# A change to a kernel

A Trainium2 kernel in Tile for eight cores. Each change is traced through the code before it is run; then its result is given, and at the end why.

## The inputs

From the reference program:

~~~python
D_MODEL = 1024
BATCH = 1
SEQ = 1024
DEPTH = 2
GRID_W = 64
CTX_LEN = 256
N_MIXERS = 2
HEAD_DIM = 64
N_HEADS = D_MODEL // HEAD_DIM
A_KV_HEADS = 4
A_GROUPS = N_HEADS // A_KV_HEADS
A_WINDOW = 128
A_BLOCK = 128
A_INNER = N_HEADS * HEAD_DIM
A_KV_DIM = A_KV_HEADS * HEAD_DIM
A_IN_DIM = 2 * A_INNER + 2 * A_KV_DIM
B_KH_MAX = 8
B_KW = 16
B_QW = 16
B_REG_W = 2 * B_KW
B_INNER = N_HEADS * HEAD_DIM
B_IN_DIM = 4 * B_INNER
ROPE_BASE = 10000.0
LN_EPS = 1e-5
NEG_INF = -1e30
DEEPNORM_ALPHA = (2.0 * DEPTH) ** 0.25
DEEPNORM_BETA = (8.0 * DEPTH) ** -0.25
N_LAYERS_A = (DEPTH + 1) // 2
N_LAYERS_B = DEPTH // 2
kernel_name = "hybrid_window_gqa_neighbourhood_diffusion_trunk"
_drawn_inputs = setup_float32
def setup_float32(seed: int = 0) -> dict:
    key = jax.random.key(0)
    ks = jax.random.split(key, 14)
    f32 = jnp.float32
    d = D_MODEL
    return {
        "x": jax.random.normal(ks[0], (BATCH, SEQ, d), f32),
        "c": jax.random.normal(ks[1], (BATCH, d), f32),
        "ctx": jax.random.normal(ks[2], (BATCH, CTX_LEN, d), f32),
        "c_ctx": jax.random.normal(ks[3], (d,), f32),
        "w_ada": jax.random.normal(ks[4], (DEPTH, d, 3 * d), f32) * d ** -0.5,
        "b_ada": 0.01 * jax.random.normal(ks[5], (DEPTH, 3 * d), f32),
        "ln_g": 1.0 + 0.05 * jax.random.normal(ks[6], (DEPTH, d), f32),
        "ln_b": 0.02 * jax.random.normal(ks[7], (DEPTH, d), f32),
        "a_w_in": jax.random.normal(ks[8], (N_LAYERS_A, d, A_IN_DIM), f32) * d ** -0.5,
        "a_w_out": jax.random.normal(ks[9], (N_LAYERS_A, A_INNER, d), f32) * (A_INNER ** -0.5 * DEEPNORM_BETA),
        "a_sink": 0.5 * jax.random.normal(ks[10], (N_LAYERS_A, N_HEADS), f32),
        "b_w_in": jax.random.normal(ks[11], (N_LAYERS_B, d, B_IN_DIM), f32) * d ** -0.5,
        "b_w_out": jax.random.normal(ks[12], (N_LAYERS_B, B_INNER, d), f32) * (B_INNER ** -0.5 * DEEPNORM_BETA),
        "b_rel_bias": 0.5 * jax.random.normal(ks[13], (N_LAYERS_B, N_HEADS, 2 * B_KH_MAX - 1, 2 * B_KW - 1), f32),
    }
def setup_float32(seed=0):
    import zlib
    import numpy as np
    out = dict(_drawn_inputs(seed))
    spreads = {}
    factors = {'b_ada': 8.0, 'a_sink': 34.269, 'b_rel_bias': 4.999, 'ctx': 2.826}
    for name, (base, spread) in spreads.items():
        noise = np.random.default_rng([zlib.crc32(name.encode()), seed]).standard_normal(out[name].shape)
        drawn = base * np.exp(spread * noise) if base else spread * noise
        out[name] = __import__('jax').numpy.asarray(drawn.astype(out[name].dtype))
    for name, factor in factors.items():
        out[name] = (out[name] * factor).astype(out[name].dtype)
    return out
def setup_inputs():
    return {k: jnp.asarray(v).astype(jnp.bfloat16) for k, v in setup_float32(0).items()}
~~~

## The kernel

This version passes the check below. Parts that the changes do not touch are left out, as marked.

~~~python
import math
import ml_dtypes
import numpy as np
import concourse.bass as bass
from concourse.libnrt import get_dma_mask_from_physical, logical_to_physical_core_id
from concourse.replica_groups import CoreAddress
from concourse import mybir
BF = mybir.dt.bfloat16
F32 = mybir.dt.float32
ACT = mybir.ActivationFunctionType
ALU = mybir.AluOpType
NPBF = ml_dtypes.bfloat16
GROUPS = [list(range(8))]
ALPHA = (2.0 * 2) ** 0.25
EPS = 1e-5
CORES = ("core_a", "core_b", "hbm")
CS = (0, 8, 24, 32)
TYPE = (0, 1, 1, 2)
OFF = (0, -8, -16)
NEG = -1e30
def input_shard_spec():
    return {
        "w_ada": (None, None, CORES),
        "b_ada": (None, CORES),
        "b_rel_bias": (None, CORES, None, None),
    }
def rope_tables():
    t = np.arange(1024)
    inv = 10000.0 ** (-np.arange(16) / 16.0)
    ang = np.zeros((64, 1024))
    for d in range(64):
        pos = (t // 64) if d < 32 else (t % 64)
        ang[d] = pos * inv[d % 16]
    ang = np.concatenate([ang, ang], 0)
    return np.cos(ang).astype(NPBF), np.sin(ang).astype(NPBF)
def rope_perm():
    m = np.zeros((128, 128), np.float32)
    for base in range(0, 128, 32):
        for i in range(16):
            m[base + 16 + i, base + i] = -1.0
            m[base + i, base + 16 + i] = 1.0
    return m.astype(NPBF)
def halo_masks():
    kl = np.arange(128)[:, None]
    ql = np.arange(128)[None, :]
    out = np.zeros((2, 128, 2, 128), np.float32)
    out[0, :, 0, :] = kl <= ql
    out[1, :, 1, :] = ql <= kl
    return out.astype(NPBF)
UNITS = ((0, 0, 8, 0, 0), (1, 0, 8, 1, 0), (3, 8, 8, 2, 0), (2, 8, 8, 3, 0), (2, 4, 4, 4, 0), (1, 8, 4, 4, 64))
def nb_masks():
    out = np.zeros((128, 3, 5, 128), np.float32)
    for t, n in ((0, 0), (1, 1), (2, 3)):
        for g, r0, nr, u, col0 in UNITS:
            for r in range(r0, r0 + nr):
                rs = min(max(r - 4, 0), 8)
                for qc in range(16):
                    c = 16 * n + qc
                    cq = min(max(c - 8, 0), 48)
                    for i in range(4):
                        kr = 4 * g + i
                        for kc in range(32):
                            keyc = CS[n] + kc
                            ok = rs <= kr < rs + 8 and cq <= keyc < cq + 16
                            out[i * 32 + kc, t, u, col0 + (r - r0) * 16 + qc] = 0.0 if ok else NEG
    return out.astype(NPBF)
def ap_of(t, off, dims):
    base = t[:] if not isinstance(t, bass.AP) else t
    return bass.AP(base.tensor, base.offset + off, [list(base.ap[0])] + [list(d) for d in dims])
def kernel(tc, ins, outs):
    nc = tc.nc
    PE, V, S, G = nc.tensor, nc.vector, nc.scalar, nc.gpsimd
    SY = nc.sync
    c_ident = nc.inline_tensor(np.eye(128, dtype=np.float32).astype(NPBF), name="c_ident")
    c_perm = nc.inline_tensor(rope_perm(), name="c_perm")
    cosn, sinn = rope_tables()
    c_cos = nc.inline_tensor(cosn, name="c_cos")
    c_sin = nc.inline_tensor(sinn, name="c_sin")
    c_mask = nc.inline_tensor(nb_masks().reshape(128, 1920), name="c_mask")
    c_halo = nc.inline_tensor(halo_masks().reshape(256, 256), name="c_halo")
    scr = nc.dram_tensor("scr_bias", (2, 640), BF)
    pid = SY.partition_id()
    kvh = pid // 2
    def ld(out, in_):
        return tc.keep_in_program_order(SY.dma_start(out=out, in_=in_))
    half = pid % 2
    with tc.sbuf_pool(name="sb", bufs=1) as sb, tc.psum_pool(name="ps", bufs=1) as ps:
        with tc.block(schedule_with_timeline_sim=True):
            def mm2(name="mm"):
                return ps.tile([128, 2, 512], F32, name=name, tag="mm", bufs=2)
            def pj(name="pj"):
                return ps.tile([128, 512], F32, name=name, tag="pj", bufs=3)
            def tp(name="tp"):
                return ps.tile([128, 1024], BF, name=name, tag="tp", bufs=1)
            cin = sb.tile([16, 128], BF, name="cin")
            ld(out=cin[0:8, :], in_=ins["c"][0, :].rearrange("(k p) -> k p", p=128))
            ld(out=cin[8:16, :], in_=ins["c_ctx"][:].rearrange("(k p) -> k p", p=128))
            ident = sb.tile([128, 128], BF, name="ident")
            ld(out=ident[:], in_=c_ident[:, :])
            wada = [sb.tile([128, 8, 384], BF, name=f"wada{i}", tag=f"wada{i}") for i in range(2)]
            ld(out=wada[0][:], in_=ins["w_ada"][0].rearrange("(k p) n -> p k n", p=128))
            oth = sb.tile([38, 128], BF, name="oth")
            ld(out=oth[0:6, :], in_=ins["b_ada"].rearrange("l (j p) -> (l j) p", p=128))
            xrt = sb.tile([128, 7, 1024], BF, name="xrt", tag="big1")
            wa = sb.tile([128, 8, 704], BF, name="wa", tag="wa")
            awin = ins["a_w_in"][0].rearrange("(k p) n -> p k n", p=128)
            def ldx(s, src):
                ld(out=xrt[:, s, :], in_=src)
            ld(out=wa[:, :, 0:64], in_=awin[:, :, bass.ds(kvh * 64 + 1024, 64)])
            for s in range(4):
                ldx(s, ins["x"][0, bass.ds(half * 512 + s * 128, 128), :])
            ct = sb.tile([16, 128], F32, name="ct")
            S.activation(ct[:], cin[:], ACT.Tanh, scale=0.5)
            csl = sb.tile([16, 128], BF, name="csl")
            V.scalar_tensor_tensor(csl[:], ct[:], 1.0, cin[:], ALU.add, ALU.mult)
            cp = tp("cp")
            PE.transpose(cp[:, 0:16], csl[:], ident[0:16, 0:16])
            cT = sb.tile([128, 2, 8], BF, name="cT")
            V.tensor_scalar(cT[:], cp[:, 0:16].rearrange("p (v k) -> p v k", v=2), 0.5, None, ALU.mult)
            cp2 = tp("cp2")
            PE.transpose(cp2[:, 0:6], oth[0:6, :], ident[0:6, 0:6])
            bada = sb.tile([128, 2, 3], F32, name="bada")
            V.tensor_copy(bada[:], cp2[:, 0:6].rearrange("p (l j) -> p l j", l=2))
            ma = [sb.tile([128, 8, 6], F32, name=f"ma{i}") for i in range(2)]
            ml = [sb.tile([128, 3, 2], F32, name=f"ml{i}") for i in range(2)]
            def ada(i):
                mp = pj("mp")
                for j in range(3):
                    for k in range(8):
                        PE.matmul(mp[:, 2 * j:2 * j + 2], wada[i][:, k, 128 * j:128 * j + 128], cT[:, :, k], start=(k == 0), stop=(k == 7))
                V.tensor_tensor(ml[i][:], mp[:, 0:6].rearrange("p (j v) -> p j v", j=3), bada[:, i, :].unsqueeze(2).to_broadcast([128, 3, 2]), ALU.add)
                with tc.collective(replica_groups=GROUPS, shared_outs=[ma[i][:]], sems=1) as cc:
                    inc = cc.remote_dma_broadcast_einops(ma[i][:], ml[i][:].rearrange("p j v -> p (j v)"), remote_sem=cc.sems[0], repeat="R p f -> S p R f")
                    cc.wait_inc(cc.sems[0], inc, acquire=[ma[i][:]])
                m = ma[i][:].rearrange("p r (j v) -> p (r j) v", v=2)
                return [m[:, 8 * j:8 * j + 8, :] for j in range(3)]
            shiftA, scaleA, gateA = ada(0)
            V.tensor_copy(wa[0:1, 0, 128:129], ml[0][0:1, 0, 0:1])
            ld(out=wa[:, :, 128:384], in_=awin[:, :, bass.ds(kvh * 256, 256)])
            perm = sb.tile([128, 128], BF, name="perm")
            ld(out=perm[:], in_=c_perm[:, :])
            cos = sb.tile([128, 640], BF, name="cos", tag="s_cos")
            sin = sb.tile([128, 640], BF, name="sin", tag="s_sin")
            for t_, c_ in ((cos, c_cos), (sin, c_sin)):
                ld(out=t_[:, 0:512], in_=c_[:, bass.ds(half * 512, 512)])
                ld(out=t_[:, 512:640], in_=c_[:, bass.ds(512 - half * 128, 128)])
            ldx(4, ins["ctx"][0, bass.ds(half * 128, 128), :])
            ldx(5, ins["ctx"][0, bass.ds(128 - half * 128, 128), :])
            ld(out=wada[1][:], in_=ins["w_ada"][1].rearrange("(k p) n -> p k n", p=128))
            ldx(6, ins["x"][0, bass.ds(512 - half * 128, 128), :])
            ld(out=wa[:, :, 640:704], in_=awin[:, :, bass.ds(kvh * 64 + 1280, 64)])
            ld(out=wa[:, :, 384:640], in_=awin[:, :, bass.ds(kvh * 256 + 1536, 256)])
            bz = sb.tile([2, 640], BF, name="bz")
            V.memset(bz[:], 0.0)
            ld(out=bz[:, 64:529], in_=ins["b_rel_bias"][0].rearrange("h a b -> h (a b)"))
            hm = sb.tile([128, 2, 128], BF, name="hm")
            ld(out=hm[:].rearrange("p a n -> p (a n)"), in_=c_halo[bass.ds(half * 128, 128), :])
            sink = sb.tile([128, 4], BF, name="sink")
            ld(out=sink[:], in_=ins["a_sink"][0:1, bass.ds(kvh * 4, 4)].to_broadcast([128, 4]))
            ld(out=oth[6:22, :], in_=ins["ln_g"].rearrange("l (k p) -> (l k) p", p=128))
            ld(out=oth[22:38, :], in_=ins["ln_b"].rearrange("l (k p) -> (l k) p", p=128))
            ld(out=scr[:, :], in_=bz[:])
            woa = sb.tile([128, 8, 1024], BF, name="woa", tag="woa")
            ld(out=woa[:], in_=ins["a_w_out"][0].rearrange("(k p) n -> p k n", p=128))
            def late_loads():
                mask = sb.tile([128, 3, 5, 128], BF, name="mask", tag="s_mask")
                V.tensor_scalar(mask[0:1, 0, 0, 0:1], ml[1][0:1, 0, 0:1], 0.0, None, ALU.mult)
                ld(out=mask[:], in_=c_mask[:, :].rearrange("p (t q n) -> p t q n", t=3, q=5))
                TT = sb.tile([128, 2, 376], BF, name="TT")
# ... lines 170 to 174 left out
                xo = sb.tile([128, 1024], BF, name="xo", tag="s_xo")
                ld(out=xo[0:64, :], in_=ins["x"][0, bass.ds(pid * 64, 64), :])
                ld(out=xo[64:128, :], in_=ins["x"][0, bass.ds(pid * 64 + 512, 64), :])
                co = sb.tile([32, 1024], BF, name="co")
                ld(out=co[0:16, :], in_=ins["ctx"][0, bass.ds(pid * 16, 16), :])
                ld(out=co[16:32, :], in_=ins["ctx"][0, bass.ds(pid * 16 + 128, 16), :])
                wb = sb.tile([128, 8, 512], BF, name="wb")
                bwin = ins["b_w_in"][0].rearrange("(k p) n -> p k n", p=128)
                for s in range(4):
                    ld(out=wb[:, :, s * 128:(s + 1) * 128], in_=bwin[:, :, bass.ds(pid * 128 + s * 1024, 128)])
                wob = sb.tile([128, 8, 1024], BF, name="wob")
                ld(out=wob[:], in_=ins["b_w_out"][0].rearrange("(k p) n -> p k n", p=128))
                return mask, TT, xo, co, wb, wob
            G.tensor_copy(wa[:, :, 64:128], wa[:, :, 0:64])
            xT = sb.tile([128, 8, 896], BF, name="xT", tag="big2")
            onep = sb.tile([128, 8, 2], F32, name="onep")
            shb = sb.tile([128, 8, 2], BF, name="shb")
            wv = [sb.tile([128, 8, 704], BF, name=f"wv{v}", tag=f"wv{v}") for v in range(2)]
            bq = sb.tile([128, 5, 2], F32, name="bq")
            bqs = sb.tile([128, 5, 2], F32, name="bqs")
            bv = sb.tile([128, 2, 64], F32, name="bv")
            qT = sb.tile([128, 2, 640], BF, name="qT", tag="s_qT")
            kT = sb.tile([128, 896], BF, name="kT", tag="s_kT")
            gs = sb.tile([128, 2, 640], BF, name="gs", tag="s_gs")
            va = sb.tile([128, 7, 65], BF, name="va")
            G.memset(va[:, :, 64:65], 1.0)
            qraw = sb.tile([128, 2, 512], BF, name="qraw", tag="s_qraw")
            kraw = sb.tile([128, 640], BF, name="kraw", tag="s_kraw")
            es = sb.tile([128, 4], F32, name="es")
            pcx = [sb.tile([128, 2, 2, 640], BF, name=f"pc{c}", tag=f"pc{c}") for c in range(2)]
            platt = sb.tile([128, 4, 2, 2, 384], BF, name="platt", tag="pl")
            plat = [platt[:, j] for j in range(4)]
            phl = sb.tile([128, 2, 2, 256], BF, name="phl")
            NX = 162
            oT = sb.tile([128, 8, NX], BF, name="oT", tag="s_oT")
            G.memset(oT[:, :, 160:162], 0.0)
            oTv = oT[:, :, 0:160].rearrange("p s (c n) -> p c s n", c=2)
            EB = sb.tile([128, 5, 2, 4, 128], BF, name="EB", tag="wv1")
            def warm(n, mov):
                w = mm2("warm")
                for _ in range(n):
                    PE.matmul(w[:, 0, :], ident[:], mov, start=True, stop=True)
            def xtr(b, eng, pool=None):
                t = tp("xt") if pool is None else ps.tile([128, 1024], BF, name="xt", tag="pj", bufs=3)
                for k in range(8):
                    PE.transpose(t[:, k * 128:(k + 1) * 128], xrt[:, b, k * 128:(k + 1) * 128], ident[:])
                def ev():
                    dst = xT[:, :, b * 128:(b + 1) * 128]
                    src = t[:].rearrange("p (k n) -> p k n", k=8)
                    if eng is S:
                        S.copy(dst, src)
                    else:
                        V.tensor_copy(dst, src)
                return ev
            def mod0(lo, hi, ks=8):
                for k in range(ks, 8):
                    S.activation(wv[0][:, k, lo:hi], wa[:, k, lo:hi], ACT.Copy, scale=onep[:, k, 0:1])
                for k in range(ks):
                    V.tensor_scalar(wv[0][:, k, lo:hi], wa[:, k, lo:hi], onep[:, k, 0:1], None, ALU.mult)
            def mod1(lo, hi):
                G.tensor_tensor(wv[1][:, :, lo:hi], wa[:, :, lo:hi], onep[:, :, 1:2].to_broadcast([128, 8, hi - lo]), ALU.mult)
            def bias(j0, j1):
                bp = pj("bp")
                for j in range(j0, j1):
                    for k in range(8):
                        PE.matmul(bp[:, 2 * j:2 * j + 2], wa[:, k, 128 * j:128 * j + 128], shb[:, k, :], start=(k == 0), stop=(k == 7))
                V.tensor_copy(bq[:, j0:j1, :], bp[:, 2 * j0:2 * j1].rearrange("p (j v) -> p j v", v=2))
                if j0 > 0:
                    V.tensor_scalar(bqs[:, j0:j1, :], bq[:, j0:j1, :], 0.125 if j0 == 1 else 0.5, None, ALU.mult)
            def bias_v():
                bvp = pj("bvp")
                for v in range(2):
                    for k in range(8):
                        PE.matmul(bvp[:, v * 64:v * 64 + 64], shb[:, k, v:v + 1].to_broadcast([128, 128]), wa[:, k, 640:704], start=(k == 0), stop=(k == 7))
                V.tensor_copy(bv[:], bvp[:, 0:128].rearrange("p (v n) -> p v n", v=2))
            def proj(j, o, n, v):
                p = pj()
                for k in range(8):
                    PE.matmul(p[:, 0:n], wv[v][:, k, 128 * j:128 * j + 128], xT[:, k, o:o + n], start=(k == 0), stop=(k == 7))
                return p
            def rope_mm(raw, n):
                rp = pj("rp")
                PE.matmul(rp[:, 0:n], perm[:], raw, start=True, stop=True)
                return rp
            def rope_dve(dst, raw, rp, co_, n):
                t2 = sb.tile([128, 512], BF, name="t2", tag="t2", bufs=2)
                V.tensor_tensor(t2[:, 0:n], raw, cos[:, co_:co_ + n], ALU.mult)
                t1 = sb.tile([128, 512], BF, name="t1", tag="t1", bufs=2)
                V.tensor_tensor(t1[:, 0:n], rp[:, 0:n], sin[:, co_:co_ + n], ALU.mult)
                V.tensor_tensor(dst, t1[:, 0:n], t2[:, 0:n], ALU.add)
            def vproj(s0, ns, v):
                vp = pj("vp")
                for b in range(ns):
                    for k in range(8):
                        PE.matmul(vp[:, b * 64:b * 64 + 64], xT[:, k, (s0 + b) * 128:(s0 + b + 1) * 128], wv[v][:, k, 640:704], start=(k == 0), stop=(k == 7))
                V.tensor_tensor(va[:, s0:s0 + ns, 0:64], vp[:, 0:ns * 64].rearrange("p (b n) -> p b n", b=ns),
                                bv[:, v:v + 1, :].to_broadcast([128, ns, 64]), ALU.add)
            def qctx(c):
                p = proj(1 + c, 512, 128, 1)
                S.activation(qT[:, c, 512:640], p[:, 0:128], ACT.Identity, bias=bqs[:, 1 + c, 1:2], scale=0.125)
            def gproj(o, n, v, c, later=False):
                p = proj(3 + c, o, n, v)
                th = sb.tile([128, 512], BF, name="th", tag="th", bufs=2)
                hb = sb.tile([128, 512], BF, name="hb", tag="hb", bufs=2)
                S.activation(th[:, 0:n], p[:, 0:n], ACT.Tanh, bias=bqs[:, 3 + c, v:v + 1], scale=0.5)
                V.tensor_scalar(hb[:, 0:n], p[:, 0:n], bq[:, 3 + c, v:v + 1], 0.5, ALU.add, ALU.mult)
                fin = lambda: V.scalar_tensor_tensor(gs[:, c, o:o + n], th[:, 0:n], 1.0, hb[:, 0:n], ALU.add, ALU.mult)
                if later:
                    return fin
                fin()
            def sc(m, col, j, c, q0, n):
                for r in range(2):
                    PE.matmul(m[:, r, col:col + n], kT[64 * r:64 * r + 64, j * 128:j * 128 + 128], qT[64 * r:64 * r + 64, c, q0:q0 + n], start=True, stop=True)
            def sel(ap, upper):
                st = 1 if upper else -1
                G.affine_select(out=ap, in_=ap, compare_op=ALU.is_ge, fill=0.0, base=0, pattern=[[0, 2], [0, 2], [st, 128]], channel_multiplier=-st)
            def s_ctx(kb, c):
                m = mm2()
                sc(m, 0, 4 + kb, c, 0, 512)
                S.activation(pcx[kb][:, c, :, 0:512], m[:], ACT.Exp)
            def s_mid(j, c):
                m = mm2()
                sc(m, 0, j, c, (j - 1) * 128, 384)
                S.activation(plat[j][:, c, :, :], m[:, :, 0:384], ACT.Exp)
            def s_edge(j):
                m = mm2()
                q0 = 0 if j == 0 else 256
                lo = 128 if j == 0 else 0
                for c in range(2):
                    sc(m, c * 256, j, c, q0, 256)
                S.activation(plat[j][:, :, :, lo:lo + 256].transpose([0, 2, 1, 3]), m[:].rearrange("p r (c n) -> p r c n", c=2), ACT.Exp)
            def s_halo():
                m = mm2()
                for c in range(2):
                    sc(m, c * 256, 6, c, 384, 128)
                    sc(m, c * 256 + 128, 6, c, 0, 128)
                S.activation(phl[:].transpose([0, 2, 1, 3]), m[:].rearrange("p r (c n) -> p r c n", c=2), ACT.Exp)
            def s_ctxq():
                m = mm2()
                for kb in range(2):
                    for c in range(2):
                        sc(m, kb * 256 + c * 128, 4 + kb, c, 512, 128)
                for kb in range(2):
                    S.activation(pcx[kb][:, :, :, 512:640].transpose([0, 2, 1, 3]), m[:, :, kb * 256:kb * 256 + 256].rearrange("p r (c n) -> p r c n", c=2), ACT.Exp)
            def masks(j):
                if j > 0:
                    sel(plat[j][:, :, :, 0:128], True)
                if j < 3:
                    sel(plat[j][:, :, :, 256:384], False)
# ... lines 324 to 332 left out
                            terms.append((phl[:, c, r, 0:128], 6))
                        if b == 0:
                            terms.append((phl[:, c, r, 128:256], 6))
                        rg = op[:, (c * 2 + r) * 65:(c * 2 + r) * 65 + 65]
                        for i, (lt, vi) in enumerate(terms):
                            PE.matmul(rg, lt, va[:, vi, :], start=(i == 0), stop=(i == len(terms) - 1))
                return op
            def den_o(op, esv):
                den = sb.tile([128, 4], F32, name="den", tag="den", bufs=2)
                o4 = op[:, 0:260].rearrange("p (a n) -> p a n", a=4)
                if esv is not None:
                    V.tensor_tensor(den[:], o4[:, :, 64], esv, ALU.add)
                    V.reciprocal(den[:], den[:])
                else:
                    V.reciprocal(den[:], o4[:, :, 64])
                return o4, den
            def mul_o(od):
                o4, den = od
                on = sb.tile([128, 2, 128], BF, name="on", tag="on", bufs=2)
                V.tensor_tensor(on[:].rearrange("p a (h n) -> p (a h) n", h=2), o4[:, :, 0:64], den[:].unsqueeze(2).to_broadcast([128, 4, 64]), ALU.mult)
                return on
            ntr = [0]
            def tr_o(on):
                ntr[0] += 1
                t = tp("ot") if ntr[0] % 3 == 1 else ps.tile([128, 256], BF, name="ot", tag="mm", bufs=2)
                for a in range(2):
                    PE.transpose(t[:, a * 128:a * 128 + 128], on[:, a, :], ident[:])
                return t
            def writeA(b, t):
                tv = t[:, 0:256]
                if b < 4:
                    V.tensor_tensor(oTv[:, :, 2 * b:2 * b + 2, 0:64], tv.rearrange("p (c s n) -> p c s n", c=2, s=2), gs[:, :, b * 128:b * 128 + 128].rearrange("p c (s n) -> p c s n", s=2), ALU.mult)
                else:
                    V.tensor_tensor(oTv[:, :, :, 64:80], tv.rearrange("p (c s n) -> p c s n", c=2, s=8), gs[:, :, 512:640].rearrange("p c (s n) -> p c s n", s=8), ALU.mult)
            with tc.manual_schedule(engines={mybir.EngineType.PE, mybir.EngineType.Activation, mybir.EngineType.DVE}):
                warm(5, ident[:].unsqueeze(1).to_broadcast([128, 4, 128]))
                ev0 = xtr(0, S)
                ev0()
                ev1 = xtr(1, V, 1)
                ev1()
                ev2 = xtr(2, S, 1)
                ev2()
                ev3 = xtr(3, V)
                ev3()
                V.tensor_scalar(onep[:], scaleA, 1.0, None, ALU.add)
                mod0(0, 128, 5)
                V.tensor_copy(shb[:], shiftA)
                mod1(0, 128)
                mod1(128, 384)
                mod1(384, 704)
                warm(3, xrt[:, 3, 0:512])
                mod0(128, 384)
                bias(0, 1)
                pk = proj(0, 0, 512, 0)
                S.activation(kraw[:, 0:512], pk[:], ACT.Identity, bias=bq[:, 0, 0:1])
                bias(1, 3)
                pq = proj(1, 0, 512, 0)
                rk = rope_mm(kraw[:, 0:512], 512)
                S.activation(qraw[:, 0, :], pq[:], ACT.Identity, bias=bqs[:, 1, 0:1], scale=0.125)
                rope_dve(kT[:, 0:512], kraw[:, 0:512], rk, 0, 512)
                pq = proj(2, 0, 512, 0)
                ev4 = xtr(4, S)
                ev4()
                rq = rope_mm(qraw[:, 0, :], 512)
                S.activation(qraw[:, 1, :], pq[:], ACT.Identity, bias=bqs[:, 2, 0:1], scale=0.125)
                rope_dve(qT[:, 0, 0:512], qraw[:, 0, :], rq, 0, 512)
                ev5 = xtr(5, V, 1)
                ev5()
                shiftB, scaleB, gateB = ada(1)
                mask, TT, xo, co, wb, wob = late_loads()
                mod0(384, 704)
                s_mid(1, 0)
                rq = rope_mm(qraw[:, 1, :], 512)
                pk = proj(0, 512, 256, 1)
                S.activation(kT[:, 512:768], pk[:, 0:256], ACT.Identity, bias=bq[:, 0, 1:2])
                s_mid(2, 0)
                rope_dve(qT[:, 1, 0:512], qraw[:, 1, :], rq, 0, 512)
                s_ctx(0, 0)
                bias_v()
                bias(3, 5)
                s_ctx(1, 0)
                vproj(0, 4, 0)
                s_mid(1, 1)
                ev6 = xtr(6, V)
                ev6()
                s_mid(2, 1)
                masks(1)
                pk = proj(0, 768, 128, 0)
# ... lines 421 to 429 left out
                cp3 = tp("cp3")
                PE.transpose(cp3[:, 0:38], oth[:], ident[0:38, 0:38])
                lngb = sb.tile([128, 2, 2, 8], F32, name="lngb")
                V.tensor_copy(lngb[:], cp3[:, 6:38].rearrange("p (a l k) -> p a l k", a=2, l=2))
                lng, lnb = lngb[:, 0], lngb[:, 1]
                g1 = sb.tile([128, 8, 2], F32, name="g1")
                b1 = sb.tile([128, 8, 2], F32, name="b1")
                b1b = sb.tile([128, 8, 2], BF, name="b1b")
                onepB = sb.tile([128, 8, 2], F32, name="onepB")
                V.tensor_scalar(onepB[:], scaleB, 1.0, None, ALU.add)
                V.tensor_tensor(g1[:], onepB[:], lng[:, 0, :].unsqueeze(2).to_broadcast([128, 8, 2]), ALU.mult)
                V.tensor_tensor(b1[:], onepB[:], lnb[:, 0, :].unsqueeze(2).to_broadcast([128, 8, 2]), ALU.mult)
                V.tensor_tensor(b1b[:], b1[:], shiftB, ALU.add)
                gb = sb.tile([128, 8], BF, name="gb")
                V.tensor_copy(gb[:], gateB[:, :, 0])
                lga = sb.tile([128, 2, 8], F32, name="lga")
                V.tensor_scalar(lga[:], lngb[:, :, 0, :], ALPHA, None, ALU.mult)
                bb = sb.tile([128, 4, 2], F32, name="bb")
                bbs = sb.tile([128, 4, 2], F32, name="bbs")
                bvc = sb.tile([128, 128], F32, name="bvc")
# ... lines 450 to 466 left out
                EBA = sb.tile([128, 5, 2, 3, 128], BF, name="EBA", tag="big1")
# ... lines 468 to 483 left out
                grow = sb.tile([128, 1024], BF, name="grow", tag="s_qraw")
                def gate_row(hf):
                    gp = pj("gp")
                    for c in range(4):
                        PE.matmul(gp[:, c * 128:c * 128 + 128], gb[:, 4 * hf + c:4 * hf + c + 1].to_broadcast([128, 128]), ident[:], start=True, stop=True)
                    S.copy(grow[:, hf * 512:hf * 512 + 512], gp[:])
                gate_row(0)
# ... lines 491 to 513 left out
                wbc = sb.tile([128, 8, 256], BF, name="wbc", tag="wbc")
# ... lines 515 to 518 left out
                oall = sb.tile([128, 8, NX], BF, name="oall")
# ... lines 520 to 522 left out
                gT = sb.tile([128, 8, 80], BF, name="gT")
                G.tensor_copy(gT[:, :, 0:64], gateA[:, :, 0:1].to_broadcast([128, 8, 64]))
                G.tensor_copy(gT[:, :, 64:80], gateA[:, :, 1:2].to_broadcast([128, 8, 16]))
                ones = sb.tile([128, 128], BF, name="ones")
                G.memset(ones[:], 1.0 / 1024.0)
                mhalf = sb.tile([128, 1], F32, name="mhalf")
                G.memset(mhalf[:], -0.5)
                axT = sb.tile([128, 2, 8, 80], BF, name="axT")
                t = tp()
                for k in range(8):
                    PE.transpose(t[:, k * 128:(k + 1) * 128], xo[:, k * 128:(k + 1) * 128], ident[:])
                S.mul(axT[:, :, :, 0:64].transpose([0, 2, 1, 3]), t[:].rearrange("p (k t n) -> p k t n", k=8, t=2), ALPHA)
                t = pj("tp2")[:, 0:128].bitcast(BF)
                for k in range(8):
                    PE.transpose(t[:, k * 32:(k + 1) * 32], co[:, k * 128:(k + 1) * 128], ident[0:32, 0:32])
                S.mul(axT[:, :, :, 64:80].transpose([0, 2, 1, 3]), t[:, 0:256].rearrange("p (k t n) -> p k t n", k=8, t=2), ALPHA)
                V.tensor_copy(bb[:], bbp[:, 0:8].rearrange("p (j v) -> p j v", j=4))
                V.tensor_copy(bvc[:], bbp[:, 128:256])
                for k in range(8):
                    V.tensor_scalar(wb[:, k, :], wb[:, k, :], g1[:, k, 0:1], None, ALU.mult)
                V.tensor_scalar(bbs[:, 0, :], bb[:, 0, :], 0.125, None, ALU.mult)
                V.tensor_scalar(bbs[:, 3, :], bb[:, 3, :], 0.5, None, ALU.mult)
                rows = sb.tile([128, 2, 1024], BF, name="rows", tag="s_mask")
                warm(3, xT[:, 0, 0:512])
                z = sb.tile([128, 2, 8, 80], BF, name="z")
                zq = sb.tile([128, 2, 8, 80], BF, name="zq")
                zn = sb.tile([128, 2, 8, 80], BF, name="zn")
                ug = [sb.tile([128, 2, 8, 320], BF, name="ug0", tag="big1"), sb.tile([128, 1, 8, 640], BF, name="ug1", tag="big2")]
                def outp(t, c0, nc_):
                    yp = pj("yp")
                    for c4 in range(nc_):
                        c = c0 + c4
                        for kc in range(8):
                            PE.matmul(yp[:, c4 * 80:c4 * 80 + 80], woa[:, kc, c * 128:c * 128 + 128], oall[:, 2 * (kc // 2) + t, (kc % 2) * 80:(kc % 2) * 80 + 80], start=(kc == 0), stop=(kc == 7))
                    sl = slice(c0, c0 + nc_)
                    V.tensor_tensor(z[:, t, sl, :], yp[:, 0:80 * nc_].rearrange("p (c n) -> p c n", c=nc_), gT[:, sl, :], ALU.mult)
                    V.tensor_tensor(z[:, t, sl, :], z[:, t, sl, :], axT[:, t, sl, :], ALU.add)
                    return lambda: S.activation(zq[:, t, sl, :], z[:, t, sl, :], ACT.Square)
                def stats(t):
                    sa = ps.tile([128, 512], F32, name="sa", tag="tp", bufs=1)
                    for c in range(8):
                        PE.matmul(sa[0:80, 0:1], z[:, t, c, :], ones[:, 0:1], start=(c == 0), stop=(c == 7))
                    mt = sb.tile([80, 4], F32, name=f"mt{t}")
# ... lines 566 to 571 left out
                    rt = sb.tile([80, 1], BF, name=f"rt{t}")
# ... lines 573 to 576 left out
                    mu = sb.tile([128, 80], BF, name=f"mu{t}")
# ... lines 578 to 582 left out
                def norm(t, rt):
                    rb = pj("rb")
                    PE.matmul(rb[:, 0:80], rt[:, 0:1].to_broadcast([80, 128]), ident[0:80, 0:80], start=True, stop=True)
                    rstd = sb.tile([128, 80], BF, name=f"rstd{t}")
                    S.copy(rstd[:], rb[:, 0:80])
                    for hf in range(2):
                        sl = slice(4 * hf, 4 * hf + 4)
                        V.tensor_tensor(zn[:, t, sl], zn[:, t, sl], rstd[:].unsqueeze(1).to_broadcast([128, 4, 80]), ALU.mult)
                V.tensor_copy(rows[0:1, 0, 0:1], oall[0:1, 0, 0:1])
                ld(out=rows[:, 0, :], in_=ins["ln_g"][1:2, :].to_broadcast([128, 1024]))
                ld(out=rows[:, 1, :], in_=ins["ln_b"][1:2, :].to_broadcast([128, 1024]))
                outp(0, 0, 4)()
                outp(0, 4, 2)()
                outp(0, 6, 2)()
                rt0 = stats(0)
                warm(2, z[:, 0].rearrange("p c n -> p (c n)")[:, 0:512])
                norm(0, rt0)
                outp(1, 0, 4)()
                outp(1, 4, 4)()
                pieces = [(ug[0][:, 0], zn[:, 0, 0:4]), (ug[0][:, 1], zn[:, 0, 4:8]), (ug[1][:, 0], zn[:, 1])]
                with tc.collective(replica_groups=GROUPS, shared_outs=[ug[0][:], ug[1][:]], sems=3) as cc:
                    incs = []
                    def bc(i):
                        dst, src = pieces[i]
                        incs.append(cc.remote_dma_broadcast_einops(dst, src.rearrange("p c n -> p (c n)"), remote_sem=cc.sems[i], repeat="R p f -> S p R f"))
                    def uch(f, k):
                        if f == 0:
                            return ug[0][:, k // 4, :, (k % 4) * 80:(k % 4) * 80 + 80]
                        return ug[1][:, 0, :, k * 80:k * 80 + 80]
                    def projB(p, f, j, k0, k1):
                        for k in range(k0, k1):
                            PE.matmul(p, wb[:, k, 128 * j:128 * j + 128], uch(f, k)[:, :, 0:64], start=(k == 0), stop=(k == 7))
                    V.tensor_copy(EBv[:, :, 2, :], EBv[:, :, 1, :])
                    bc(0)
                    bc(1)
                    rt1 = stats(1)
                    cc.wait_inc(cc.sems[0], incs[0], acquire=[pieces[0][0]])
                    acc = {1: mm2("ak")[:, 0, :]}
                    projB(acc[1], 0, 1, 0, 4)
                    norm(1, rt1)
                    bc(2)
                    cc.wait_inc(cc.sems[1], incs[1], acquire=[pieces[1][0]])
                    cc.wait_inc(cc.sems[2], incs[2], acquire=[pieces[2][0]])
                def fold(k0, k1):
                    for k in range(k0, k1):
                        V.tensor_tensor(wob[:, k, :], wob[:, k, :], grow[:], ALU.mult)
                fold(0, 4)
                h1 = sb.tile([128, 8, 2, 64], BF, name="h1", tag="s_oT")
                for c in range(8):
                    G.tensor_scalar(h1[:, c, :, :], zn[:, :, c, 0:64], lga[:, 0, c:c + 1], lga[:, 1, c:c + 1], ALU.mult, ALU.add)
                qB = sb.tile([128, 4, 16, 16], BF, name="qB", tag="s_cos")
                kB = sb.tile([128, 256], BF, name="kB")
                kreg = sb.tile([128, 4, 16, 32], BF, name="kreg", tag="wada0")
                vTB = sb.tile([128, 4, 16, 32], BF, name="vTB", tag="wada1")
                vT = sb.tile([128, 16, 64], BF, name="vT")
                gsB = sb.tile([128, 4, 16, 16], BF, name="gsB", tag="s_sin")
                vreg = sb.tile([128, 18, 2, 65], BF, name="vreg", tag="wa")
                G.memset(vreg[:, :, :, 64:65], 1.0)
                oTB = sb.tile([128, 8, 2, 64], BF, name="oTB", tag="s_qraw")
                pcB = [sb.tile([128, 2, 2, 4, 128], BF, name=f"pcB{c}", tag=f"pc{c}") for c in range(2)]
                PU = sb.tile([128, 4, 2, 4, 128], BF, name="PU", tag="pl")
                PZ = sb.tile([128, 2, 4, 256], BF, name="PZ", tag="wv0")
                G.memset(PZ[:, :, :, 0:64], 0.0)
                G.memset(PZ[:, :, :, 192:256], 0.0)
                def ev_q(p, f):
                    S.activation(qB[:, :, 8 * f:8 * f + 8, :].transpose([0, 2, 1, 3]), p.rearrange("p (r n c) -> p r n c", r=8, n=4), ACT.Identity, scale=0.125, bias=bbs[:, 0, 0:1])
                def ev_k(p, f):
                    for a in range(2):
                        V.tensor_scalar(kreg[:, 2 * a:2 * a + 2, 8 * f:8 * f + 8, :], ap_of(p, CS[2 * a], [[8, 2], [64, 8], [1, 32]]), bb[:, 1, 0:1], None, ALU.add)
                def ev_v(p, f):
                    S.activation(vT[:, 8 * f:8 * f + 8, :].rearrange("p r c -> p (r c)"), p, ACT.Identity, bias=bb[:, 2, 0:1])
                    for a in range(2):
                        G.tensor_copy(vTB[:, 2 * a:2 * a + 2, 8 * f:8 * f + 8, :], ap_of(vT, 512 * f + CS[2 * a], [[8, 2], [64, 8], [1, 32]]))
                def ev_g(p, f):
                    pr = p.rearrange("p (r n c) -> p r n c", r=8, n=4)
                    th = sb.tile([128, 512], BF, name="th", tag="th", bufs=2)
                    S.activation(th[:].rearrange("p (n r c) -> p r n c", n=4, r=8), pr, ACT.Tanh, bias=bbs[:, 3, 0:1], scale=0.5)
                    hb = sb.tile([128, 512], BF, name="hb", tag="hb", bufs=2)
                    V.tensor_scalar(hb[:].rearrange("p (n r c) -> p r n c", n=4, r=8), pr, bb[:, 3, 0:1], 0.5, ALU.add, ALU.mult)
                    return lambda: V.scalar_tensor_tensor(gsB[:, :, 8 * f:8 * f + 8, :].rearrange("p n r c -> p n (r c)"), th[:].rearrange("p (n x) -> p n x", n=4), 1.0, hb[:].rearrange("p (n x) -> p n x", n=4), ALU.add, ALU.mult)
                def ctx_k(f):
                    p = pj("ck")
                    for k in range(8):
                        PE.matmul(p[:, 0:128], wbc[:, k, 0:128], uch(f, k)[:, :, 64:80], start=(k == 0), stop=(k == 7))
                    V.tensor_scalar(kB[:, 128 * f:128 * f + 128], p[:, 0:128], bb[:, 1, 1:2], None, ALU.add)
                ucx = sb.tile([128, 8, 256], BF, name="ucx", tag="s_ucx")
                for hh in range(2):
                    G.tensor_copy(ucx[:, 4 * hh:4 * hh + 4, 0:128].rearrange("p k (r t) -> p k r t", r=8), ug[0][:, hh].rearrange("p r (k t) -> p k r t", k=4)[:, :, :, 64:80])
                G.tensor_copy(ucx[:, :, 128:256].rearrange("p k (r t) -> p k r t", r=8), ug[1][:, 0].rearrange("p r (k t) -> p k r t", k=8)[:, :, :, 64:80])
                def ctx_v(f):
                    vp = pj("vp")
                    for k in range(8):
                        PE.matmul(vp[:, 0:128], ucx[:, k, 128 * f:128 * f + 128], wbc[:, k, 128:256], start=(k == 0), stop=(k == 7))
                    V.tensor_tensor(vreg[:, 16 + f, :, 0:64], vp[:, 0:128].rearrange("p (h n) -> p h n", h=2), bvc[:].rearrange("p (h n) -> p h n", h=2), ALU.add)
                def u_ctx(c, f):
                    m = mm2()
                    for h in range(2):
                        PE.matmul(m[:, h, :], kB[64 * h:64 * h + 64, 128 * c:128 * c + 128], qB[64 * h:64 * h + 64, :, 8 * f:8 * f + 8, :].rearrange("p n r c -> p n (r c)"), start=True, stop=True)
                    S.activation(pcB[c][:, :, f, :, :].rearrange("p h n q -> p h (n q)"), m[:], ACT.Exp)
                def u_reg(u):
                    m = mm2()
                    for g, r0, nr, u_, col in UNITS:
                        if u_ != u:
                            continue
                        for n in range(4):
                            for h in range(2):
                                PE.matmul(m[:, h, n * 128 + col:n * 128 + col + 16 * nr], kreg[64 * h:64 * h + 64, n, 4 * g:4 * g + 4, :].rearrange("p r c -> p (r c)"),
                                          qB[64 * h:64 * h + 64, n, r0:r0 + nr, :].rearrange("p r c -> p (r c)"), start=True, stop=True)
                    if u < 4:
                        dst = PU[:, u].rearrange("p h n q -> p h (n q)")
                        S.activation(dst, m[:], ACT.Exp)
                        return lambda: V.tensor_tensor(dst, dst, EB[:, u].rearrange("p h n q -> p h (n q)"), ALU.mult)
                    dst = PZ[:, :, :, 64:192]
                    S.activation(dst, m[:].rearrange("p h (n q) -> p h n q", n=4), ACT.Exp)
                    return lambda: V.tensor_tensor(dst, dst, EB[:, u], ALU.mult)
                def vtr(g):
                    t = tp("vt")
                    for n in range(4):
                        PE.transpose(t[:, n * 128:n * 128 + 128], vTB[:, n, 4 * g:4 * g + 4, :].rearrange("p r c -> p (r c)"), ident[:])
                    return lambda: V.tensor_copy(vreg[:, 4 * g:4 * g + 4, :, 0:64], t[:, 0:512].rearrange("p (n h d) -> p n h d", n=4, h=2))
                def pvB(a, n0):
                    op = pj("op")
                    for i_, n in enumerate((n0, n0 + 1)):
                        for h in range(2):
                            terms = [(pcB[c][:, h, a, n, :], 16 + c) for c in range(2)]
                            if a == 0:
                                terms = [(PU[:, 0, h, n, :], n), (PU[:, 1, h, n, :], 4 + n), (PZ[:, h, n, 0:128], 8 + n)] + terms
                            else:
                                terms = [(PU[:, 3, h, n, :], 8 + n), (PU[:, 2, h, n, :], 12 + n), (PZ[:, h, n, 128:256], 4 + n)] + terms
                            r = op[:, (i_ * 2 + h) * 65:(i_ * 2 + h) * 65 + 65]
                            for i, (lt, vi) in enumerate(terms):
                                PE.matmul(r, lt, vreg[:, vi, h, :], start=(i == 0), stop=(i == len(terms) - 1))
                    return op
                def writeB(a, n0, t):
                    V.tensor_tensor(oTB[:, :, a, 16 * n0:16 * n0 + 32].rearrange("p s (n c) -> p n s c", n=2), t[:, 0:256].rearrange("p (n s c) -> p n s c", n=2, s=8), gsB[:, n0:n0 + 2, 8 * a:8 * a + 8, :], ALU.mult)
# ... lines 718 to 775 left out
                op1 = pvB(0, 2)
                on0 = mul_o(den_o(op0, None))
                op2 = pvB(1, 0)
                t0_ = tr_o(on0)
                d1 = den_o(op1, None)
                on1 = mul_o(d1)
                t1_ = tr_o(on1)
                op3 = pvB(1, 2)
                d2 = den_o(op2, None)
                writeB(0, 0, t0_)
                on2 = mul_o(d2)
                t2_ = tr_o(on2)
                d3 = den_o(op3, None)
                writeB(0, 2, t1_)
                on3 = mul_o(d3)
# ... lines 791 to 793 left out
            oallB = sb.tile([128, 8, 128], BF, name="oallB", tag="s_kraw")
# ... lines 795 to 797 left out
            with tc.manual_schedule(engines={mybir.EngineType.PE, mybir.EngineType.Activation, mybir.EngineType.DVE}):
                hn = sb.tile([128, 1024], BF, name="hn", tag="s_qT")
                xs = sb.tile([128, 512], BF, name="xs", tag="s_kT")
                tz = sb.tile([128, 512], F32, name="tz", tag="s_ucx")
                st6 = sb.tile([128, 2, 6], F32, name="st6")
                mv = sb.tile([128, 4], F32, name="mv")
                yps = [pj("y2"), pj("y2")]
                for hf in range(2):
                    for c in range(4):
                        PE.matmul(yps[hf][:, c * 128:c * 128 + 128], h1[:, 4 * hf + c, :, :].rearrange("p t n -> p (t n)"), ident[:], start=(c == 0), stop=False)
                warm(6, vTB[:, 0].rearrange("p r c -> p (r c)"))
                for hf in range(2):
# ... lines 810 to 812 left out
                V.bn_aggr(mv[:, 0:2], st6[:].rearrange("p a b -> p (a b)"))
                V.tensor_scalar(mv[:, 3:4], mv[:, 1:2], EPS, None, ALU.add)
                G.tensor_tensor(mv[:, 2:3], mv[:, 3:4], mhalf[:], ALU.pow)
                V.scalar_tensor_tensor(tz[:], yps[0][:], mv[:, 0:1], rows[:, 0, 0:512], ALU.subtract, ALU.mult)
# ... lines 817 to 820 left out
        hg = sb.tile([128, 2, 8, 512], BF, name="hg", tag="woa")
        V.tensor_tensor(hn[:, 512:1024], xs[:], rows[:, 1, 512:1024], ALU.add)
        with tc.collective(replica_groups=GROUPS, shared_outs=[hg[:]], sems=4) as cc:
            for arm in tc.SwitchCoreId([mybir.EngineType.Pool], n=128):
# ... lines 825 to 829 left out
                for hf in range(2):
                    cc.remote_dma(hg[:, hf, r, :], hn[:, 512 * hf:512 * hf + 512], remote_sem=cc.sems[2 * (r // 4) + hf], pid=dst.pnc, routing_id=dst.rid, dma_engine_mask=masks[r])
                if r == 0:
                    for g in range(2):
                        for hf in range(2):
                            cc.wait_inc(cc.sems[2 * g + hf], sum(m.bit_count() for m in masks[4 * g:4 * g + 4]), acquire=[hg[:, hf, 4 * g:4 * g + 4, :]])
        ov = outs[0][0].rearrange("(t r p) (h n) -> t h p r n", t=2, r=8, h=2)
        with tc.If(pid == 0):
            for hf in range(2):
                for g in range(2):
                    for t in range(2):
                        SY.dma_start(out=ov[t, hf][:, 4 * g:4 * g + 4, :], in_=hg[64 * t:64 * t + 64, hf, 4 * g:4 * g + 4, :])
~~~

## The check

Each version is built for the chip and then run in the instruction-level simulator with its race detector on. The run must end, and the outputs must be finite and agree with the reference within bounds. A version can fail by a data race, a semaphore race, a deadlock, NaN or inf, wrong values, a read of memory that it has not written, or a refusal by the build. The simulator fills memory that was never written with NaN and refuses most reads of bytes that still belong to an earlier tile. Tile gives a tile its slot at its first write; tiles of one tag take their slots in the order in which the code first writes them, while other ready work may be reordered; a deadlock over slots is found when the kernel is built.

## Change 1, to the kernel above

~~~diff
--- before.py
+++ after.py
@@ -79,12 +79,24 @@
     c_mask = nc.inline_tensor(nb_masks().reshape(128, 1920), name="c_mask")
     c_halo = nc.inline_tensor(halo_masks().reshape(256, 256), name="c_halo")
     scr = nc.dram_tensor("scr_bias", (2, 640), BF)
-    pid = SY.partition_id()
-    kvh = pid // 2
     def ld(out, in_):
         return tc.keep_in_program_order(SY.dma_start(out=out, in_=in_))
-    half = pid % 2
     with tc.sbuf_pool(name="sb", bufs=1) as sb, tc.psum_pool(name="ps", bufs=1) as ps:
+        wada = [sb.tile([128, 8, 384], BF, name=f"wada{i}", tag=f"wada{i}") for i in range(2)]
+        cin = sb.tile([16, 128], BF, name="cin")
+        ident = sb.tile([128, 128], BF, name="ident")
+        oth = sb.tile([38, 128], BF, name="oth")
+        SY.dma_start(out=wada[0][:], in_=ins["w_ada"][0].rearrange("(k p) n -> p k n", p=128))
+        S.dma_start(out=cin[0:8, :], in_=ins["c"][0, :].rearrange("(k p) -> k p", p=128))
+        S.dma_start(out=cin[8:16, :], in_=ins["c_ctx"][:].rearrange("(k p) -> k p", p=128))
+        S.dma_start(out=ident[:], in_=c_ident[:, :])
+        S.dma_start(out=oth[0:6, :], in_=ins["b_ada"].rearrange("l (j p) -> (l j) p", p=128))
+        act0 = sb.tile([128, 1], F32, name="act0")
+        G.memset(act0[:], 0.0)
+        S.activation(act0[:], act0[:], ACT.Tanh)
+        pid = SY.partition_id()
+        kvh = pid // 2
+        half = pid % 2
         with tc.block(schedule_with_timeline_sim=True):
             def mm2(name="mm"):
                 return ps.tile([128, 2, 512], F32, name=name, tag="mm", bufs=2)
@@ -92,15 +104,6 @@
                 return ps.tile([128, 512], F32, name=name, tag="pj", bufs=3)
             def tp(name="tp"):
                 return ps.tile([128, 1024], BF, name=name, tag="tp", bufs=1)
-            cin = sb.tile([16, 128], BF, name="cin")
-            ld(out=cin[0:8, :], in_=ins["c"][0, :].rearrange("(k p) -> k p", p=128))
-            ld(out=cin[8:16, :], in_=ins["c_ctx"][:].rearrange("(k p) -> k p", p=128))
-            ident = sb.tile([128, 128], BF, name="ident")
-            ld(out=ident[:], in_=c_ident[:, :])
-            wada = [sb.tile([128, 8, 384], BF, name=f"wada{i}", tag=f"wada{i}") for i in range(2)]
-            ld(out=wada[0][:], in_=ins["w_ada"][0].rearrange("(k p) n -> p k n", p=128))
-            oth = sb.tile([38, 128], BF, name="oth")
-            ld(out=oth[0:6, :], in_=ins["b_ada"].rearrange("l (j p) -> (l j) p", p=128))
             xrt = sb.tile([128, 7, 1024], BF, name="xrt", tag="big1")
             wa = sb.tile([128, 8, 704], BF, name="wa", tag="wa")
             awin = ins["a_w_in"][0].rearrange("(k p) n -> p k n", p=128)
@@ -372,10 +375,10 @@
                 ev1()
                 ev2 = xtr(2, S, 1)
                 ev2()
-                ev3 = xtr(3, V)
+                ev3 = xtr(3, S)
                 ev3()
                 V.tensor_scalar(onep[:], scaleA, 1.0, None, ALU.add)
-                mod0(0, 128, 5)
+                mod0(0, 128, 6)
                 V.tensor_copy(shb[:], shiftA)
                 mod1(0, 128)
                 mod1(128, 384)
~~~

### Trace

1. The diff, hunk by hunk.
   - Hunk 1: `pid`, `kvh` and `half` move inside the pool scope, after five new DMA starts. `wada`, `cin`, `ident` and `oth` are created before `tc.block`. `wada[0]` loads on `SY`; `cin`, `ident` and `oth[0:6]` load on `S`, all without `ld`. A new tile `act0` [128,1] F32 gets a `G.memset` and an in-place `S.activation` Tanh.
   - Hunk 2: the old creations and `ld` calls of those tiles leave the block.
   - Hunk 3: `xtr(3, V)` becomes `xtr(3, S)`, touching tag `tp` and `xT[:, :, 384:512]`. `mod0(0, 128, 5)` becomes `mod0(0, 128, 6)`, touching `wv[0][:, k, 0:128]`.

2. Does any name get used before it is bound? `pid` is now bound after the DMA starts. Those five DMAs use `ins["w_ada"][0]`, `ins["c"][0, :]`, `ins["c_ctx"][:]`, `c_ident[:, :]` and `ins["b_ada"]`; none contains `pid`, `half` or `kvh`. The first use of `kvh` is `bass.ds(kvh * 64 + 1024, 64)` and the first of `half` is in the `x` loads, both inside the block. The final `tc.If(pid == 0)` is outside `tc.block` but after the binding, in the same function. All names are bound in time.

3. Are the moved loads complete, byte for byte? `cin[0:8]` and `cin[8:16]` cover 16 partitions, which `S.activation(ct[:], cin[:], ...)` reads. `ident` is written whole, [128,128]. `wada[0]` takes [128,8,384] from 1024 rows of 384 columns, which matches `w_ada` sharded over eight cores (3072/8 = 384). `oth[0:6]` takes 2 x 3 rows of 128. The source expressions are identical to the removed ones, so no operand shape changes.

4. Is a DMA from `S` legal? The Trainium skill's page on DMA says a DMA issued from ACT is hardware-generated like one from SP, and that casts belong to the software path. Sources here are bf16 (`setup_inputs` casts everything, and `c_ident` is `NPBF`) and destinations are `BF`. No cast, transpose or accumulate occurs, so these are plain loads. Each destination on the SBUF side takes partitions from dim 0: `wada[0][:]` is p, k, n, and `oth[0:6, :]` is rows then columns. Legal.

5. Without `ld`, the DMAs carry no `keep_in_program_order`. Does anything depend on that order? The five DMAs write disjoint bytes: `wada0`, `cin` rows 0-7, `cin` rows 8-15, `ident`, `oth` rows 0-5. The same page warns that two DMAs on one queue are not ordered in completion, so the queue alone does not show a reader that its own load has landed.
   - `S.activation(ct[:], cin[:], ...)` reads both halves of `cin`. It is on the queue that issued them, which alone gives nothing; Tile records the tile accesses as read after write and emits the waits.
   - `PE.transpose(cp[:, 0:16], csl[:], ident[0:16, 0:16])` reads `ident`, tracked likewise.
   - `PE.transpose(cp2[:, 0:6], oth[0:6, :], ...)` needs rows 0-5 only.
   - `wada[0]` is read by the matmuls of `ada(0)`.
   There is no hand-written semaphore in the removed lines, so no wait was lost with them.

6. Does the boundary of `tc.block` cut those dependencies? The writers are outside and the readers inside. The printed code crosses the boundary in the other direction: `V.tensor_tensor(hn[:, 512:1024], xs[:], rows[:, 1, 512:1024], ALU.add)` stands after the block and reads tiles written within it, and `hg` with `tag="woa"` takes the slot of an inner tile. The pools `sb` and `ps` enclose the block and the dependency history belongs to the tiles. Nothing printed resets the history at block entry; the crossing relies on the same tile tracking.

7. Slots with reuse. Tag `wada0` holds `wada[0]`, then `kreg`; tag `wada1` holds `wada[1]`, then `vTB`. First writes: `wada[0]` now before the block, `kreg` first written by `ev_k` far later. `wada[1]` is still first written by its `ld` inside the block, although it is created outside; a slot is given at first write, so creation position is harmless. The last reader of `wada[0]` is `ada(0)` and of `wada[1]` is `ada(1)`, before their successors. The order within each tag is unchanged.

8. `oth` is written in pieces: rows 0-5 outside, rows 6-21 (`ln_g`) and 22-37 (`ln_b`) inside through `ld`. `PE.transpose(cp3[:, 0:38], oth[:], ident[0:38, 0:38])` reads all 38 rows, and 6+16+16 = 38. It is one tile under one name, so no new owner appears. Every byte is written.

9. `act0`. `G.memset(act0[:], 0.0)` writes 128 F32 values before the activation reads them, so is the Tanh input defined? Yes: memset on one engine, read on another, ordered by Tile as read after write. Output equals input address with the same access pattern, one element per partition, and tanh(0) is finite. Nothing reads `act0` afterwards. The tile has its own tag, adds one small SBUF allocation, and touches no PSUM, so the GpSimd restriction on PSUM does not apply. The Tanh function is already used by `ct`, and a bias-less activation of that kind already occurs there.

10. `xtr(3, S)`. With `pool=None` the tile is `tp("xt")`, tag `tp`, one buffer. The sequence on that tag begins `cp`, `cp2`, xt(0), xt(3), xt(4). PE in program order: transposes 0, 1, 2, 3, then the warm matmuls. xt(3) needs xt(0) released by `ev0` on `S`. `S` order: `ev0`, `ev2`, `ev3`. `ev2` waits on transposes of block 2, which use a `pj` slot (three buffers: `mp`, xt(1), xt(2)), and PE issues them before those of block 3. Then `ev3` waits on transposes of block 3, which wait for their slot only on `ev0`. Is there a cycle? `S` waits on PE, PE waits on an earlier `S` instruction; none. xt(4) later waits on `ev3`, also earlier on `S`.

11. The value of `ev3`: the branch `if eng is S: S.copy(dst, src)` writes `xT[:, :, 384:512]` bf16 from bf16 PSUM with eight groups of 128. The source is [128,1024] BF, 2 KiB, one bank. ScalarE may read PSUM at any dtype aligned to its element, per the skill's PSUM page. The same bytes result as with VectorE.

12. `mod0(0, 128, 6)`. The first loop is `range(6, 8)` on `S`: k = 6, 7. The second is `range(6)` on `V`: k = 0 to 5. Previously `S` did 5, 6, 7 and `V` did 0 to 4. Together they still cover k = 0..7 once each, so `proj(0, 0, 512, 0)` finds all eight slices. Both forms compute `wa * onep[:, k, 0:1]`. `onep` is written by `V` just before; `S` reaches k = 6 after `ev3`, and waits on that `V` write, which itself waits on `ev1` and the first collective. `V` no longer waits for block 3. No `V` instruction ahead of `onep` needs a later `S` one.

13. The first collective itself is untouched: `ma`, `ml`, its semaphore and `wait_inc` keep their lines. Only the arrival time of its inputs moves, and the reading waits are on those inputs.

14. Weighing. Lines left out (part of `late_loads`, `stats`, others) are not touched by the diff. No uncovered read, lost wait, slot cycle or illegal operand was found. The riskiest new access is the read of `wada[0]`, `cin` and `ident` inside the block after writes outside it; Tile's access tracking on those tiles closes it, with the `hn` and `hg` lines showing tiles already crossing a block boundary. The forecast is that the version passes.

Verdict before the run: it passes the check (chance of passing: 90 in 100).

### Result

The version deadlocked.

~~~text
concourse.bass_interp.DeadlockException: Deadlock detected!
Tile kreg_1302 (needed by I-1338, InstTensorScalarPtr from kernel.py::654) is waiting for a slot of tag 'wada0' of pool 'sb' (bufs=1); all of that tag's slots are held by wada0_100.
If the tiles on a line above must be live at the same time, raise bufs= for their tag or give some of them another tag.
Core 0, ins I-1339, InstTensorScalarPtr from kernel.py::654 deadlocked waiting for instruction I-1338, InstTensorScalarPtr from kernel.py::654 to start in instruction I-1339
Core 0, ins I-1359, InstTensorScalarPtr from kernel.py::664 deadlocked waiting for instruction I-1339, InstTensorScalarPtr from kernel.py::654 to start in instruction I-1359
Core 0, ins I-1361, InstMatmult from kernel.py::692 deadlocked waiting for instruction I-1338, InstTensorScalarPtr from kernel.py::654 to complete in instruction I-1361
Core 0, ins I-1362, InstMatmult from kernel.py::692 deadlocked waiting for instruction I-1338, InstTensorScalarPtr from kernel.py::654 to complete in instruction I-1362
Core 0, ins I-1362, InstMatmult from kernel.py::692 deadlocked waiting for instruction I-1361, InstMatmult from kernel.py::692 to start in instruction I-1362
Core 0, ins I-1363, InstMatmult from kernel.py::692 deadlocked waiting for instruction I-1361, InstMatmult from kernel.py::692 to start in instruction I-1363
Core 0, ins I-1364, InstMatmult from kernel.py::692 
~~~

## Trying a fix

The message, cut at its end, says that kreg_1302, first written by I-1338 (line 654, ev_k), waits for the one slot of tag 'wada0', still held by wada0_100. The matmuls of ada(0), last readers of wada[0], stand long before, so order and lifetime are not at fault. Change 1 moved the first write, SY.dma_start into wada[0], ahead of tc.block; the slot is evidently not handed back inside that block. I-1339, I-1359 and the matmuls only follow. A tile claimed before the block, read inside it and holding its tag's only slot needs a tag without successor inside. kreg (4096 bytes) can follow woa (16384): woa is last read by outp(1, 4, 4), and hg comes after the block. A fresh tag would hardly fit. wada[1], with successor vTB, is likewise created outside; its creation moves back inside.

~~~diff
--- before.py
+++ after.py
@@ -83,5 +83,5 @@
         return tc.keep_in_program_order(SY.dma_start(out=out, in_=in_))
     with tc.sbuf_pool(name="sb", bufs=1) as sb, tc.psum_pool(name="ps", bufs=1) as ps:
-        wada = [sb.tile([128, 8, 384], BF, name=f"wada{i}", tag=f"wada{i}") for i in range(2)]
+        wada = [sb.tile([128, 8, 384], BF, name="wada0", tag="wada0")]
         cin = sb.tile([16, 128], BF, name="cin")
         ident = sb.tile([128, 128], BF, name="ident")
@@ -105,4 +105,5 @@
             def tp(name="tp"):
                 return ps.tile([128, 1024], BF, name=name, tag="tp", bufs=1)
+            wada.append(sb.tile([128, 8, 384], BF, name="wada1", tag="wada1"))
             xrt = sb.tile([128, 7, 1024], BF, name="xrt", tag="big1")
             wa = sb.tile([128, 8, 704], BF, name="wa", tag="wa")
@@ -636,5 +637,5 @@
                 qB = sb.tile([128, 4, 16, 16], BF, name="qB", tag="s_cos")
                 kB = sb.tile([128, 256], BF, name="kB")
-                kreg = sb.tile([128, 4, 16, 32], BF, name="kreg", tag="wada0")
+                kreg = sb.tile([128, 4, 16, 32], BF, name="kreg", tag="woa")
                 vTB = sb.tile([128, 4, 16, 32], BF, name="vTB", tag="wada1")
                 vT = sb.tile([128, 16, 64], BF, name="vT")
~~~

No printed tile inside the block now asks for the slot of wada0. Tag woa runs woa, kreg, hg, with disjoint lives, and both slot sizes stay 16384 and 6144 bytes, so the space total is unchanged. All early DMA starts remain. The risks are a left-out tile on tag wada0 or woa, and a second fault behind the deadlock in the DMA or collective order. Neither is visible in the printed lines, so passing is likely. Chance of passing: 85 in 100.

The patched version passed the check.

The run confirms that, with `kreg` on tag `woa` and `wada[1]` created inside, the version passes in the simulator; it was not run on a chip. The patch cures the fault and keeps all early loads. The wait of `hg` for its slot now includes `kreg`'s reads. Moving `wada[1]` was not tested alone, nor was "A fresh tag would hardly fit". A joint tile with `PU` under `pl` (8192 + 4096 = 12288 bytes) is another place, not run.

## Why change 1 failed

The deciding rule comes from the message together with the repair, not from a skill page: a slot taken before the block was not handed back while the block was being ordered, however early its last reader comes. That the release falls after the block is the likely mechanism; the message does not state it. Before the change, `wada[0]` was first written inside the block, as its successor is.

On a chip. The build stops while the instructions are being ordered, so no program exists and nothing reaches a chip.

The trace in hindsight. Step 7 went wrong. It named the right pair, "Tag `wada0` holds `wada[0]`, then `kreg`", but checked only the order of first writes and that the last reader precedes `kreg`. It assumed that a last read frees the slot wherever the tile was first written.

Step 6 hid the gap. It cited `hn` and `hg` with `tag="woa"`, which go from inside the block to outside. `hg` shows that an inner tile's slot can be reused after the block; it says nothing of an outer tile's slot being reused within. Data dependencies across the boundary were treated as if they also settled release.

Of the tiles newly written before the block, `cin`, `ident`, `oth` and `act0` have no successor on their tags in the printed lines. Only `wada[0]` does, so that was the one place to question. Step 14 repeated the error: it reported that no slot cycle was found, and it took the reads across the block boundary, not the slot, for the riskiest point. Steps 10 and 12, on `ev3` and `mod0`, hold: those lines are unchanged in the patched version, which passed.

To carry over. When a tile's first write is moved ahead of a `tc.block`, check whether a later tile inside that block shares its tag with all slots taken. A finished last read inside the block did not free the slot here.
